# A change to a kernel

A Trainium2 kernel in raw Bass for eight cores. Each change is traced through the code before it is run; then its result is given, and at the end why.

## The inputs

From the reference program:

~~~python
D_MODEL = 2048
BATCH = 1
SEQ = 256
DEPTH = 1
CHUNK = 64
N_META = 16
MIX_DIM = D_MODEL
MLA_HEADS = 8
D_NOPE = 128
D_ROPE = 64
D_QK = D_NOPE + D_ROPE
D_V = 128
Q_RANK = 384
KV_RANK = 512
ROPE_THETA = 10000.0
ATTN_DIM = MLA_HEADS * D_V
Q_BLOCK = 128
CONV_DIM = MIX_DIM - ATTN_DIM
CONV_WIDTH = 3
IN_DIM = Q_RANK + KV_RANK + D_ROPE + 3 * CONV_DIM
PEER_HEADS = 8
N_KEYS = 128
N_EXPERTS = N_KEYS * N_KEYS
D_KEY = 256
D_HALF = D_KEY // 2
PEER_TOPK = 16
PEER_BLOCK = 128
DEEPNORM_ALPHA = (2.0 * DEPTH) ** 0.25
DEEPNORM_BETA = (8.0 * DEPTH) ** -0.25
EPS = 1e-5
NEG_INF = -1e30
kernel_name = "hybrid_mla_shortconv_peer_deepnorm"
_drawn_inputs = setup_inputs
def setup_inputs(seed: int = 0) -> dict:
    key = jax.random.key(seed)
    ks = jax.random.split(key, 24)
    f32 = jnp.float32
    def nrm(k, shape, scale):
        return jax.random.normal(k, shape, f32) * scale
    def gain(k, shape):
        return 1.0 + 0.02 * jax.random.normal(k, shape, f32)
    return {
        "x": nrm(ks[0], (BATCH, SEQ, D_MODEL), 1.0),
        "meta_tokens": nrm(ks[1], (N_META, D_MODEL), 1.0),
        "ln0_g": gain(ks[2], (D_MODEL,)),
        "ln0_b": nrm(ks[3], (D_MODEL,), 0.02),
        "w_in": nrm(ks[4], (DEPTH, D_MODEL, IN_DIM), D_MODEL ** -0.5),
        "q_norm_g": gain(ks[5], (DEPTH, Q_RANK)),
        "kv_norm_g": gain(ks[6], (DEPTH, KV_RANK)),
        "w_uq": nrm(ks[7], (DEPTH, Q_RANK, MLA_HEADS * D_QK), Q_RANK ** -0.5),
        "w_ukv": nrm(ks[8], (DEPTH, KV_RANK, MLA_HEADS * (D_NOPE + D_V)), KV_RANK ** -0.5),
        "conv_w": nrm(ks[9], (DEPTH, CONV_WIDTH, CONV_DIM), CONV_WIDTH ** -0.5),
        "attn_out_g": gain(ks[10], (DEPTH, ATTN_DIM)),
        "conv_out_g": gain(ks[11], (DEPTH, CONV_DIM)),
        "w_o": nrm(ks[12], (DEPTH, MIX_DIM, D_MODEL), MIX_DIM ** -0.5 * DEEPNORM_BETA),
        "ln1_g": gain(ks[13], (DEPTH, D_MODEL)),
        "ln1_b": nrm(ks[14], (DEPTH, D_MODEL), 0.02),
        "peer_w_query": nrm(ks[15], (DEPTH, D_MODEL, PEER_HEADS * D_KEY), D_MODEL ** -0.5),
        "peer_sub_keys": nrm(ks[16], (DEPTH, 2, N_KEYS, D_HALF), D_HALF ** -0.5),
        "peer_u": nrm(ks[17], (DEPTH, N_EXPERTS, D_MODEL), D_MODEL ** -0.5),
        "peer_v": nrm(ks[18], (DEPTH, N_EXPERTS, D_MODEL), DEEPNORM_BETA),
        "ln2_g": gain(ks[19], (DEPTH, D_MODEL)),
        "ln2_b": nrm(ks[20], (DEPTH, D_MODEL), 0.02),
    }
def setup_inputs(seed=0):
    import zlib
    import numpy as np
    out = dict(_drawn_inputs(seed))
    spreads = {}
    factors = {}
    for name, (base, spread) in spreads.items():
        noise = np.random.default_rng([zlib.crc32(name.encode()), seed]).standard_normal(out[name].shape)
        drawn = base * np.exp(spread * noise) if base else spread * noise
        out[name] = __import__('jax').numpy.asarray(drawn.astype(out[name].dtype))
    for name, factor in factors.items():
        out[name] = (out[name] * factor).astype(out[name].dtype)
    return out
~~~

## The kernel

This version passes the check below. Parts that the changes do not touch are left out, as marked.

~~~python
from contextlib import ExitStack
import numpy as np
import concourse.bass as bass
from concourse import mybir
ALU = mybir.AluOpType
ACT = mybir.ActivationFunctionType
AX = mybir.AxisListType
F32 = mybir.dt.float32
U32 = mybir.dt.uint32
P = 128
CORES = 8
D = 2048
KT = D // P
SEQ, META = 256, 16
L = META + SEQ
T = SEQ // CORES
J = P // T
W = D // J
PREV = 2
HEADS, D_NOPE, D_ROPE, D_V = 8, 128, 64, 128
HALF = D_ROPE // 2
D_QK = D_NOPE + D_ROPE
Q_RANK, KV_RANK = 384, 512
QT, KVT = Q_RANK // P, KV_RANK // P
HPG = HEADS // J
CONV_DIM = 1024
CT = CONV_DIM // P
CONV_W = 3
CHUNK = 64
OFF_KR = Q_RANK + KV_RANK
OFF_B = OFF_KR + D_ROPE
OFF_C = OFF_B + CONV_DIM
OFF_H = OFF_C + CONV_DIM
PEER_HEADS, N_KEYS, D_HALF, TOPK = 8, 128, 128, 16
BATCHES = PEER_HEADS // J
TILES = BATCHES * TOPK
ALPHA = 2.0 ** 0.25
EPS = 1e-5
SCALE = float(D_QK) ** -0.5
NEG = -2.0 ** 100
THETA = 10000.0
KEY_TILES = [(0, P), (P, P), (2 * P, META)]
KV_W = KV_RANK + D_ROPE + Q_RANK
RING = 15
BN = 6
class Columns:
    def __init__(self, *fields):
        self.at, self.width = {}, 0
        for name, n in fields:
            self.at[name] = (self.width, n)
            self.width += n
    def cut(self, array, name, parts=P):
        lo, n = self.at[name]
        return array[0:parts, lo:lo + n]
EARLY = Columns(("ident", P), ("same_token", P), ("block_mask", J), ("ln0_gT", KT), ("ln0_bT", KT),
                ("conv_w", CT * CONV_W), ("conv_g", CT))
ROWS = Columns(("ln0_g", W), ("ln0_b", W), ("kv_g", KV_RANK), ("q_g", Q_RANK), ("attn_g", HPG * D_V), ("mask", L),
               ("ln1_g", W), ("ln1_b", W), ("ln2_g", W), ("ln2_b", W))
MIDDLE = Columns(("key_cos", 3 * HALF), ("key_sin", 3 * HALF), ("q_cos", HALF), ("q_sin", HALF),
                 ("iota", TOPK), ("sub_keys", 2 * N_KEYS))
SPREADS = [(lo, min(512, ROWS.width - lo)) for lo in range(0, ROWS.width, 512)]
ROW_PARTS = J * len(SPREADS)
def order_of_tokens(core):
    own = META + core * T
    first = list(range(own - PREV, own + T))
    return first + [p for p in list(range(META, L)) + list(range(META)) if p not in first]
# ... lines 67 to 70 left out
    def tables(positions):
        ang = positions.astype(np.float32)[:, None] * inv[None, :]
        return np.cos(ang), np.sin(ang)
# ... lines 74 to 82 left out
        "mask": np.broadcast_to(mask, (J, L)), "key_cos": key_cos.reshape(P, -1), "key_sin": key_sin.reshape(P, -1),
        "q_cos": q_cos, "q_sin": q_sin, "iota": np.broadcast_to(np.arange(TOPK), (P, TOPK)),
    }
X_ORDER = (2, 0, 1)
STREAM = ([("x", t) for t in X_ORDER]
          + [item for i in range(KT // 2) for item in (("ch", 2 * i), ("ch", 2 * i + 1), ("kvq", i))]
          + [("uq", k) for k in range(QT)] + [("b", k) for k in range(KT // 2)] + [("uk", k) for k in range(2)]
          + [("uv", k) for k in range(2)] + [("wo", k) for k in range(KT)] + [("pq", k) for k in range(KT)])
N_LOADS = len(STREAM)
STREAM += [(kind, g) for g in range(TILES) for kind in ("u", "v")]
PLACE = {item: n for n, item in enumerate(STREAM)}
def build(nc, x_all, early_in, rows_in, middle_in, weights, peer_u, peer_v, out):
    ctx = ExitStack()
    def sb(name, shape, dt=F32):
        return ctx.enter_context(nc.sbuf_tensor(name, shape, dt))
    def sem(name):
        return ctx.enter_context(nc.semaphore(name))
    with ctx:
        ring = sb("ring", [P, RING, D])
        early, middle = sb("early", [P, EARLY.width]), sb("middle", [P, MIDDLE.width])
        rows_sb = sb("rows_sb", [P, ROWS.width])
        hT = sb("hT", [P, KT * L])
        own_h = sb("own_h", [P, W])
        stats, own_stats = sb("stats", [P, 3, J * BN]), sb("own_stats", [P, BN])
        spread_stats = sb("spread_stats", [P, J, BN])
        mv = sb("mv", [P, 4, 2])
        std, rstd = sb("std", [P, 4]), sb("rstd", [P, 1])
        ln0_scale = sb("ln0_scale", [P, 3, 2])
        ones, eps = sb("ones", [P, P]), sb("eps", [P, 1])
        y, tap = sb("y", [P, CT, T]), sb("tap", [P, CT, T])
        square = sb("square", [P, KV_RANK])
        mean_sq = sb("mean_sq", [P, 8])
        rms = sb("rms", [P, 8])
        ckv = sb("ckv", [P, 3, KV_RANK])
# ... lines 117 to 124 left out
        pT, pTm = sb("pT", [P, 2 * HPG * P]), sb("pTm", [META, HPG * P])
        on, mixA = sb("on", [P, HPG, D_V]), sb("mixA", [P, HPG, P])
        bsb, oc, mixC = sb("bsb", [P, CONV_DIM // J]), sb("oc", [P, CT, T]), sb("mixC", [P, CT, T])
        conv_rms = sb("conv_rms", [P, T])
        tv, ti = sb("tv", [P, 2, TOPK]), sb("ti", [P, 2, TOPK], U32)
        tif = sb("tif", [P, 2, TOPK])
        best, bi = sb("best", [P, TOPK]), sb("bi", [P, TOPK], U32)
        bhl, bhlf = sb("bhl", [P, 2, TOPK], U32), sb("bhlf", [P, 2, TOPK])
        key = sb("key", [P, 2, TOPK])
        row_f, rows = sb("row_f", [P, TOPK]), sb("rows", [P, TILES], U32)
        gate, gsum = sb("gate", [P, TOPK]), sb("gsum", [P, 4])
        dot, acted = sb("dot", [P, TILES]), sb("acted", [P, TILES])
        def reuse(buffer, *shapes):
            lo = 0
            for shape in shapes:
                n, names = int(np.prod(shape)), "abc"[:len(shape)]
                yield buffer[:, lo:lo + n].rearrange(f"p ({' '.join(names)}) -> p {' '.join(names)}",
                                                     **dict(zip(names, shape)))
                lo += n
            assert lo <= buffer.shape[1]
        resid, h1, h1_alpha, spread, mixing, sc, sc2, pqT, cand = reuse(
            hT, (W,), (W,), (W,), (J, P), (TILES, T), (2, N_KEYS), (2, N_KEYS), (2, P), (TOPK * TOPK,))
# ... lines 147 to 159 left out
        psum = ctx.enter_context(nc.psum_tensor("psum", [P, 8 * 512], F32))
        ps = [psum[:, b * 512:(b + 1) * 512] for b in range(8)]
        h1_rows = psum[:, 4 * 512:8 * 512]
        ident, same_token = EARLY.cut(early, "ident"), EARLY.cut(early, "same_token")
        landed = [sem(f"landed{s}") for s in range(RING)]
        gathered = [sem(f"gathered{s}") for s in range(RING)]
        early_loaded, rows_loaded, middle_loaded = sem("early_loaded"), sem("rows_loaded"), sem("middle_loaded")
        blocks_made, rows_spread, rows_copied = sem("blocks_made"), sem("rows_spread"), sem("rows_copied")
        used = {kind: sem(f"{kind}_used") for kind in ("ch", "kvq", "uq", "b", "uk", "uv", "wo", "pq", "u", "v")}
        vec_step = sem("vec_step")
        eps_set, var_ready, rooted = sem("eps_set"), sem("var_ready"), sem("rooted")
        ln0_scaled, x_normed_act, x_normed_dve = sem("ln0_scaled"), sem("x_normed_act"), sem("x_normed_dve")
        own_picked, own_ready = sem("own_picked"), sem("own_ready")
        stats_spread, stats_folded = sem("stats_spread"), sem("stats_folded")
# ... lines 174 to 190 left out
                                                                 sem("oc_summed"), sem("mixC_ready"))
        spread_ready = sem("spread_ready")
        h1_ready, h1_turned, h1T_act, h1T_dve, h1_spread = (sem("h1_ready"), sem("h1_turned"), sem("h1T_act"),
                                                            sem("h1T_dve"), sem("h1_spread"))
        pq_copied, pq_turned, pqT_copied, keyed, sc_copied = (sem("pq_copied"), sem("pq_turned"), sem("pqT_copied"),
                                                              sem("keyed"), sem("sc_copied"))
        best_shifted, gate_exped, rows_ready, gated = (sem("best_shifted"), sem("gate_exped"), sem("rows_ready"),
                                                       sem("gated"))
        gelu_done, mixing_ready = sem("gelu_done"), sem("mixing_ready")
        out_ready, stored = sem("out_ready"), sem("stored")
        def slot(kind, k, width=D):
            return ring[:, PLACE[kind, k] % RING, 0:width]
        def wait_landed(eng, kind, k):
            n = PLACE[kind, k]
            if n < N_LOADS:
                eng.wait_ge(landed[n % RING], 16 * (n // RING + 1))
            else:
                loads = len(range(n % RING, N_LOADS, RING))
                eng.wait_ge(gathered[n % RING], 16 * (n // RING + 1 - loads))
        def wait_slot_free(eng, n):
            if n >= RING:
                kind, k = STREAM[n - RING]
                if kind == "x":
                    eng.wait_ge(hT_odd, KT // 2)
                else:
                    eng.wait_ge(used[kind], k + 1)
        spread_banks = (0, 1, 2, 4, 5, 6, 7, 0, 1)
        assert len(spread_banks) == len(SPREADS)
        def ch_part(k, which, g):
            return slot("ch", k).rearrange("p (w g n) -> p w g n", w=2, g=2)[:, which, g]
        def kvq_part(k, lo, n):
            return slot("kvq", k // 2, 2 * KV_W).rearrange("p (k n) -> p k n", k=2)[:, k % 2, lo:lo + n]
        block = ctx.enter_context(nc.Block())
        @block.sync
        def _(sp):
            for n in range(N_LOADS):
                kind, k = STREAM[n]
                wait_slot_free(sp, n)
                if kind == "x":
                    lo, rows_n = KEY_TILES[k]
                    sp.dma_start(ring[0:rows_n, n % RING, :], x_all[lo:lo + rows_n, :]).then_inc(landed[n % RING], 16)
                    if k == X_ORDER[-1]:
                        sp.dma_start(middle[:, :], middle_in[:, :]).then_inc(middle_loaded, 16)
                else:
                    src = weights[kind][k]
                    sp.dma_start(ring[:, n % RING, 0:src.shape[1]], src).then_inc(landed[n % RING], 16)
            sp.wait_ge(out_ready, 1)
            sp.dma_start(out[:, 0:W // 2], resid[:, 0:W // 2]).then_inc(stored, 16)
            sp.wait_ge(stored, 2 * 16)
        @block.gpsimd
        def _(pool):
            pool.wait_ge(early_loaded, 16)
            nc.gpsimd.tensor_copy(row_blocks[:, 0:ROW_PARTS * T].rearrange("p (c t) -> p c t", t=T),
                                  ident[0:ROW_PARTS, 0:ROW_PARTS].unsqueeze(2).to_broadcast([ROW_PARTS, ROW_PARTS, T])
                                  ).then_inc(blocks_made, 1)
            for g in range(TILES):
                if g % TOPK == 0:
                    pool.wait_ge(rows_ready, g // TOPK + 1)
                for kind, table in (("u", peer_u), ("v", peer_v)):
                    n = PLACE[kind, g]
                    wait_slot_free(pool, n)
                    pool.indirect_dma_start(ring[:, n % RING, :], None, table[:, :],
                                            bass.IndirectOffsetOnAxis(ap=rows[:, g:g + 1], axis=0)
                                            ).then_inc(gathered[n % RING], 16)
        @block.tensor
        def _(pe):
            mm = nc.tensor.matmul
            def rows_of(j, n=T):
                return slice(j * n, (j + 1) * n)
            def fold_stats(bank, count):
                pe.wait_ge(stats_spread, count)
                mm(ps[bank][:, 0:J * BN], same_token, spread_stats[:, :, :].rearrange("p j s -> p (j s)"),
                   start=True, stop=True).then_inc(stats_folded, 1)
            def spread_rows(n):
                lo, w = SPREADS[n]
                if spread_banks[n] in spread_banks[:n]:
                    pe.wait_ge(rows_copied, spread_banks.index(spread_banks[n]) + 1)
                mm(ps[spread_banks[n]][:, 0:w], row_blocks[:, n * P:(n + 1) * P], row_chunks[:, 0:w],
                   start=True, stop=True).then_inc(rows_spread, 1)
            pe.wait_ge(early_loaded, 16)
            pe.wait_ge(rows_loaded, 16)
            pe.wait_ge(blocks_made, 1)
# ... lines 273 to 281 left out
            for k in range(KT):
                if k >= 4:
                    pe.wait_ge(hT_even if k % 2 == 0 else hT_odd, (k - 4) // 2 + 1)
                for t, (lo, n) in enumerate(KEY_TILES):
                    last = nc.tensor.transpose(ps[4 + k % 4][:, lo:lo + n], slot("x", t)[0:n, k * P:(k + 1) * P],
                                               ident[0:n, 0:n])
                last.then_inc(h_turned, 1)
            def conv_inputs(k):
                pe.wait_ge(hT_even if k % 2 == 0 else hT_odd, k // 2 + 1)
                wait_landed(pe, "ch", k)
                for which in range(2):
                    for g in range(2):
                        last = mm(ps[which][rows_of(g, 64), :], hT[:, k, 0:64], ch_part(k, which, g),
                                  start=k == 0, stop=k == KT - 1)
                last.then_inc(used["ch"], 1)
            def latent(k):
                wait_landed(pe, "kvq", k // 2)
                for t in range(2):
                    mm(ps[4 + t][:, :], hT[:, k, t * P:(t + 1) * P], kvq_part(k, 0, KV_RANK),
                       start=k == 0, stop=k == KT - 1)
                    last = mm(ps[2][:, t * D_ROPE:(t + 1) * D_ROPE], hT[:, k, t * P:(t + 1) * P],
                              kvq_part(k, KV_RANK, D_ROPE), start=k == 0 and t == 0, stop=k == KT - 1 and t == 1)
                if k == KT - 1:
                    last.then_inc(kv_done, 1)
            def latent_quarters(i):
                first, final = i == 0, i == KT // J - 1
                for what, bank, at, lo, n, tokens in (
                        ("ckv", 6, 0, 0, KV_RANK, slice(L - T, L)),
                        ("q", 7, 0, KV_RANK + D_ROPE, Q_RANK, slice(PREV, PREV + T)),
                        ("kr", 7, Q_RANK, KV_RANK, D_ROPE, slice(L - T, L))):
                    for j in range(J):
                        k = J * i + j
                        last = mm(ps[bank][rows_of(j), at:at + n], hT[:, k, tokens], kvq_part(k, lo, n),
                                  start=first and what != "kr", stop=final and what != "q")
                        if what == "kr" and j % 2 == 1:
                            last.then_inc(used["kvq"], 1)
# ... lines 318 to 328 left out
            def gate_b(i):
                wait_landed(pe, "b", i)
                if i == 0:
                    pe.wait_ge(c_copied, 1)
                w = slot("b", i).rearrange("p (k j n) -> p k j n", k=2, j=J)
                for kk in range(2):
                    k = 2 * i + kk
                    for j in range(J):
                        last = mm(ps[0][rows_of(j), 0:CONV_DIM // J], hT[:, k, PREV:PREV + T], w[:, kk, j],
                                  start=k == 0, stop=k == KT - 1)
                last.then_inc(used["b"], 1)
# ... lines 340 to 437 left out
            def project(n):
                wait_landed(pe, "wo", n)
                for j in range(J):
                    if n < CT:
                        stat = mixC[:, n, :]
                    else:
                        h = n - CT
                        stat = mixA[:, h % HPG, (h // HPG) * T:(h // HPG + 1) * T]
                    last = mm(ps[1][rows_of(j), :], stat, slot("wo", n)[:, j * W:(j + 1) * W],
                              start=False, stop=n == KT - 1)
                last.then_inc(used["wo"], 1)
            pe.wait_ge(av_act, 1)
            pe.wait_ge(av_dve, 1)
            for i in range(HPG):
                for m in range(KVT):
# ... lines 453 to 459 left out
                    if i == HPG - 1 and m % 2 == 1:
                        last.then_inc(used["uv"], 1)
            mm(ps[1][:, :], ident, own_h[:, :], start=True, stop=False)
            pe.wait_ge(mixC_ready, 1)
            project(0)
            project(1)
            pe.wait_ge(o_squared, 1)
            mm(ps[3][:, 0:1], same_token, mean_sq[:, 4:5], start=True, stop=True).then_inc(o_summed, 1)
            project(2)
            project(3)
            pe.wait_ge(o_normed, 1)
            for i in range(HPG):
                last = nc.tensor.transpose(ps[3][:, P + i * P:P + (i + 1) * P], on[:, i, :], ident)
            last.then_inc(o_turned, 1)
            for n in range(4, CT):
                project(n)
            pe.wait_ge(mixA_ready, 1)
            for n in range(CT, KT):
                project(n)
            fold_stats(3, 1)
            pe.wait_ge(h1_ready, 1)
            for m in range(J):
                last = nc.tensor.transpose(ps[2 + m // 2][:, (m % 2) * P:(m % 2 + 1) * P], h1[:, m * P:(m + 1) * P],
                                           ident)
            last.then_inc(h1_turned, 1)
            def query(n):
                wait_landed(pe, "pq", n)
                batch, i = n // (KT // 2), n % (KT // 2)
                w = slot("pq", n).rearrange("p (k j n) -> p k j n", k=2, j=J)
                for kk in range(2):
                    k = 2 * i + kk
                    for j in range(J):
                        last = mm(ps[batch][rows_of(j), 0:2 * D_HALF], h1T[:, k % J, (k // J) * T:(k // J + 1) * T],
                                  w[:, kk, j], start=k == 0, stop=k == KT - 1)
                last.then_inc(used["pq"], 1)
            def turn_query(batch):
                pe.wait_ge(pq_copied, batch + 1)
                if batch:
                    pe.wait_ge(sc_copied, batch)
                for c in range(2):
                    last = nc.tensor.transpose(ps[3][:, c * P:(c + 1) * P], pq[:, c * D_HALF:(c + 1) * D_HALF], ident)
                last.then_inc(pq_turned, 1)
            def score_keys(batch):
                pe.wait_ge(pqT_copied, batch + 1)
                sub = MIDDLE.cut(middle, "sub_keys")
                for c in range(2):
                    last = mm(ps[3][:, (2 + c) * P:(3 + c) * P], pqT[:, c, :], sub[:, c * N_KEYS:(c + 1) * N_KEYS],
                              start=True, stop=True)
                last.then_inc(keyed, 1)
# ... lines 509 to 514 left out
            score_keys(0)
            pe.wait_ge(spread_ready, 1)
            for j in range(J):
                last = mm(ps[4 + j][:, :], spread[:, j, :], h1, start=True, stop=True)
            last.then_inc(h1_spread, 1)
            for n in range(KT // 2 + 1, KT):
                query(n)
            turn_query(1)
            score_keys(1)
            mm(ps[0][:, :], ident, h1_alpha, start=True, stop=False)
            for g in range(TILES):
                pe.wait_ge(mixing_ready, g + 1)
                wait_landed(pe, "v", g)
                for j in range(J):
                    last = mm(ps[0][rows_of(j), :], mixing[:, g, :], slot("v", g)[:, j * W:(j + 1) * W],
                              start=False, stop=g == TILES - 1)
                last.then_inc(used["v"], 1)
            fold_stats(3, 2)
        @block.scalar
        def _(act):
            act.dma_start(early[:, :], early_in[:, :]).then_inc(early_loaded, 16)
            act.dma_start(row_chunks[:, :], rows_in[:, :]).then_inc(rows_loaded, 16)
            def copy_rows(n):
                lo, w = SPREADS[n]
                act.wait_ge(rows_spread, n + 1)
                nc.scalar.copy(rows_sb[:, lo:lo + w], ps[spread_banks[n]][:, 0:w]).then_inc(rows_copied, 1)
            def root(o, mean_square, scale=1.0):
                nc.scalar.activation(o, mean_square, ACT.Sqrt, scale=scale, bias=eps[0:o.shape[0], :]
                                     ).then_inc(rooted, 1)
            def deviation(norm, col, parts=P):
                act.wait_ge(var_ready, norm)
                root(std[0:parts, col:col + 1], mv[0:parts, col, 1:2])
            act.wait_ge(eps_set, 1)
# ... lines 548 to 557 left out
            for k in range(0, KT, 2):
                act.wait_ge(h_turned, k + 1)
                nc.scalar.activation(hT[:, k, :], ps[4 + k % 4][:, 0:L], ACT.Identity, scale=g0[:, k:k + 1],
                                     bias=b0[:, k:k + 1]).then_inc(hT_even, 1)
            def mean_square(src, dim, col, done, parts=P):
                nc.scalar.activation(square[0:parts, 0:src.shape[-1]], src, ACT.Square, scale=float(dim) ** -0.5,
                                     accum_out=mean_sq[0:parts, col:col + 1]).then_inc(done, 1)
            act.wait_ge(used["kvq"], KT // 2)
            nc.scalar.copy(q_part, ps[7][:, 0:Q_RANK + D_ROPE]).then_inc(q_parted, 1)
            nc.scalar.copy(csb, ps[0][:, :]).then_inc(c_copied, 1)
# ... lines 568 to 610 left out
            def queries(batch):
                act.wait_ge(used["pq"], (batch + 1) * KT // 2)
                if batch:
                    act.wait_ge(pq_turned, batch)
                nc.scalar.copy(pq[:, :], ps[batch][:, 0:2 * D_HALF]).then_inc(pq_copied, 1)
                act.wait_ge(pq_turned, batch + 1)
                if batch:
                    act.wait_ge(keyed, batch)
                nc.scalar.copy(pqT, ps[3][:, 0:2 * P].rearrange("p (c n) -> p c n", c=2)
                               ).then_inc(pqT_copied, 1)
            def softmax_gate(batch):
                act.wait_ge(best_shifted, batch + 1)
                nc.scalar.activation(gate[:, :], best[:, :], ACT.Exp, bias=gsum[:, 0:1], scale=1.0,
                                     accum_out=gsum[:, 1:2]).then_inc(gate_exped, 1)
# ... lines 625 to 628 left out
            for g in range(TILES):
                act.wait_ge(used["u"], g + 1)
                nc.scalar.activation(acted[:, g:g + 1], dot[:, g:g + 1], ACT.Gelu).then_inc(gelu_done, 1)
                act.wait_ge(gelu_done, g + 1)
                if g % TOPK == 0:
                    act.wait_ge(gated, g // TOPK + 1)
                nc.scalar.activation(mixing[:, g, :], mixing[:, g, :], ACT.Copy, scale=acted[:, g:g + 1]
                                     ).then_inc(mixing_ready, 1)
            deviation(5, 3)
            act.wait_ge(out_ready, 2)
            act.dma_start(out[:, W // 2:], resid[:, W // 2:]).then_inc(stored, 16)
        @block.vector
        def _(dve):
            steps = [0]
            def step(ins):
                steps[0] += 1
                ins.then_inc(vec_step, 1)
            def settle():
                dve.wait_ge(vec_step, steps[0])
            def link(ins):
                step(ins)
                settle()
            roots = [0]
            def rooted_next():
                roots[0] += 1
                dve.wait_ge(rooted, roots[0])
            def block_stats(src):
                link(nc.vector.bn_stats(own_stats[:, :], src))
                mask = EARLY.cut(early, "block_mask")
                shape = [P, J, BN]
                nc.vector.tensor_tensor(spread_stats[:, :, :], own_stats[:, :].unsqueeze(1).to_broadcast(shape),
                                        mask.unsqueeze(2).to_broadcast(shape), ALU.mult).then_inc(stats_spread, 1)
            def block_norm(o, src, g, b, bank, count, done, pieces=1):
                dve.wait_ge(stats_folded, count)
                nc.vector.bn_aggr(mv[:, 3, :], ps[bank][:, 0:J * BN]).then_inc(var_ready, 1)
                dve.wait_ge(var_ready, 3 + count)
                cuts = [slice(n * W // pieces, (n + 1) * W // pieces) for n in range(pieces)]
                step(nc.vector.scalar_tensor_tensor(out=resid, in0=src, scalar=mv[:, 3, 0:1], in1=g,
                                                    op0=ALU.subtract, op1=ALU.mult))
                rooted_next()
                link(nc.vector.reciprocal(rstd[:, :], std[:, 3:4]))
                for cut in cuts:
                    nc.vector.scalar_tensor_tensor(out=o[:, cut], in0=resid[:, cut], scalar=rstd[:, 0:1], in1=b[:, cut],
                                                   op0=ALU.mult, op1=ALU.add).then_inc(done, 1)
            def row_stats(t):
                n = KEY_TILES[t][1]
                wait_landed(dve, "x", t)
                for c in range(J):
                    step(nc.vector.bn_stats(stats[0:n, t, c * BN:(c + 1) * BN],
                                            slot("x", t)[0:n, c * 512:(c + 1) * 512]))
                settle()
                nc.vector.bn_aggr(mv[0:n, t, :], stats[0:n, t, :]).then_inc(var_ready, 1)
            def row_scale(t):
                n = KEY_TILES[t][1]
                rooted_next()
                link(nc.vector.reciprocal(ln0_scale[0:n, t, 0:1], std[0:n, t:t + 1]))
                if t == 0:
                    nc.vector.tensor_scalar(ln0_scale[:, t, 1:2], mv[:, t, 0:1], ln0_scale[:, t, 0:1], -1.0,
                                            ALU.mult, ALU.mult).then_inc(ln0_scaled, 1)
                else:
                    nc.vector.tensor_scalar(slot("x", t)[0:n], slot("x", t)[0:n], mv[0:n, t, 0:1],
                                            ln0_scale[0:n, t, 0:1], ALU.subtract, ALU.mult).then_inc(x_normed_dve, 1)
            nc.vector.memset(eps[:, :], EPS).then_inc(eps_set, 1)
            nc.vector.memset(ones[:, :], 1.0)
# ... lines 693 to 700 left out
            for k in range(1, KT, 2):
                dve.wait_ge(h_turned, k + 1)
                nc.vector.tensor_scalar(hT[:, k, :], ps[4 + k % 4][:, 0:L], g0[:, k:k + 1], b0[:, k:k + 1],
                                        ALU.mult, ALU.add).then_inc(hT_odd, 1)
            dve.wait_ge(own_picked, 1)
            dve.wait_ge(rows_copied, len(SPREADS))
# ... lines 707 to 725 left out
            def rotate(o, other, src, cos, sin, done):
                lo, hi = slice(0, HALF), slice(HALF, D_ROPE)
                for half, other_half in ((lo, hi), (hi, lo)):
                    step(nc.vector.tensor_tensor(o[..., half], src[..., half], cos, ALU.mult))
                    step(nc.vector.tensor_tensor(other[..., half], src[..., other_half], sin, ALU.mult))
                settle()
                nc.vector.tensor_tensor(o[..., lo], o[..., lo], other[..., lo], ALU.subtract).then_inc(done, 1)
                nc.vector.tensor_tensor(o[..., hi], o[..., hi], other[..., hi], ALU.add).then_inc(done, 1)
            def rotate_keys(t, raw):
                n = KEY_TILES[t][1]
                if t:
                    dve.wait_ge(krot_ready, 2 * t)
                cos, sin = (MIDDLE.cut(middle, name, n)[:, t * HALF:(t + 1) * HALF] for name in ("key_cos", "key_sin"))
                rotate(krot[0:n, t, :], rope_a[0:n, :], raw, cos, sin, krot_ready)
            def rms_norm(o, src, col, gain, done, parts=P):
                rooted_next()
                link(nc.vector.reciprocal(rms[0:parts, col:col + 1], rms[0:parts, col:col + 1]))
                nc.vector.scalar_tensor_tensor(out=o, in0=src, scalar=rms[0:parts, col:col + 1], in1=gain,
                                               op0=ALU.mult, op1=ALU.mult).then_inc(done, 1)
# ... lines 745 to 771 left out
            nc.vector.tensor_copy(qrT[:, :, :], ps[5][0:D_ROPE, 0:HPG * P].rearrange("p (i n) -> p i n", i=HPG)
                                  ).then_inc(qrT_ready, 1)
            dve.wait_ge(used["uk"], 2)
            nc.vector.tensor_copy(qp[:, 1, :], ps[7][:, :]).then_inc(qp_dve, 1)
            dve.wait_ge(qp_turned, 2)
            nc.vector.tensor_copy(qpT[:, :, P:], ps[7][:, :].rearrange("p (m n) -> p m n", m=KVT)).then_inc(qpT_dve, 1)
            for i in range(HPG):
                dve.wait_ge(scored, i + 1)
                link(nc.vector.tensor_tensor(prob[:, i, :], ps[2 + i][:, 0:L], ROWS.cut(rows_sb, "mask"), ALU.add))
                link(nc.vector.tensor_reduce(smx[:, i, 0:1], prob[:, i, :], AX.X, ALU.max))
                nc.vector.tensor_scalar(smx[:, i, 1:2], smx[:, i, 0:1], -SCALE, None, ALU.mult).then_inc(shifted, 1)
            for i in range(HPG):
                dve.wait_ge(exped, i + 1)
# ... lines 785 to 789 left out
            link(nc.vector.tensor_tensor(oc[:, :, :].rearrange("p (j i) t -> p j i t", i=2), bT,
                                         y[:, :, :].rearrange("p (j i) t -> p j i t", i=2), ALU.mult))
            nc.vector.tensor_tensor(tap[:, :, :], oc[:, :, :], oc[:, :, :], ALU.mult).then_inc(oc_squared, 1)
            dve.wait_ge(p_turned, 1)
            nc.vector.tensor_copy(pTm[:, :], ps[5][0:META, 0:HPG * P]).then_inc(pTm_copied, 1)
# ... lines 795 to 804 left out
            link(nc.vector.reciprocal(rms[:, 4:5], rms[:, 4:5]))
            attn_g = ROWS.cut(rows_sb, "attn_g").rearrange("p (i n) -> p i n", i=HPG)
            nc.vector.scalar_tensor_tensor(out=on[:, :, :], in0=ps[2][:, 0:HPG * D_V].rearrange("p (i n) -> p i n", i=HPG),
                                           scalar=rms[:, 4:5], in1=attn_g, op0=ALU.mult, op1=ALU.mult
                                           ).then_inc(o_normed, 1)
            dve.wait_ge(o_turned, 1)
            nc.vector.tensor_copy(mixA[:, :, :], ps[3][:, P:P + HPG * P].rearrange("p (i n) -> p i n", i=HPG)
                                  ).then_inc(mixA_ready, 1)
            dve.wait_ge(used["wo"], KT)
            block_stats(ps[1][:, :])
            block_norm(h1, ps[1][:, :], ROWS.cut(rows_sb, "ln1_g"), ROWS.cut(rows_sb, "ln1_b"), 3, 1, h1_ready)
            dve.wait_ge(h1_ready, 1)
            nc.vector.tensor_tensor(spread, same_token.unsqueeze(1).to_broadcast([P, J, P]),
                                    EARLY.cut(early, "block_mask").unsqueeze(2).to_broadcast([P, J, P]), ALU.mult)
            nc.vector.tensor_scalar(h1_alpha, h1, ALPHA, None, ALU.mult).then_inc(spread_ready, 1)
            dve.wait_ge(h1_turned, 1)
            nc.vector.tensor_copy(h1T[:, 2:4, :], ps[3][:, 0:2 * P].rearrange("p (m n) -> p m n", m=2)
                                  ).then_inc(h1T_dve, 1)
            def top16(values, indices, src, spare):
                link(nc.vector.max(values[:, 0:8], src))
                step(nc.vector.max_index(indices[:, 0:8], values[:, 0:8], src))
                link(nc.vector.match_replace(spare, values[:, 0:8], src, -3.0e38))
                link(nc.vector.max(values[:, 8:16], spare))
                step(nc.vector.max_index(indices[:, 8:16], values[:, 8:16], spare))
            def pick(batch):
                dve.wait_ge(keyed, batch + 1)
                nc.vector.tensor_copy(sc, ps[3][:, 2 * P:4 * P].rearrange("p (c n) -> p c n", c=2)
                                      ).then_inc(sc_copied, 1)
                dve.wait_ge(sc_copied, batch + 1)
                for c in range(2):
                    top16(tv[:, c, :], ti[:, c, :], sc[:, c, :], sc2[:, c, :])
# ... lines 836 to 841 left out
                if batch:
                    dve.wait_ge(gated, batch)
                top16(best[:, :], bi[:, :], cand, cand2)
                settle()
                nc.vector.tensor_scalar(gsum[:, 0:1], best[:, 0:1], -1.0, None, ALU.mult).then_inc(best_shifted, 1)
                step(nc.vector.tensor_scalar(bhl[:, 0, :], bi[:, :], 4, None, ALU.logical_shift_right))
                link(nc.vector.tensor_scalar(bhl[:, 1, :], bi[:, :], TOPK - 1, None, ALU.bitwise_and))
# ... lines 849 to 852 left out
                                             bhlf[:, :, :].rearrange("p c k -> p (c k)").unsqueeze(2).to_broadcast(pairs),
                                             ALU.is_equal))
                for c in range(2):
                    step(nc.vector.tensor_tensor(hot[:, c], hot[:, c], tif[:, c, :].unsqueeze(1).to_broadcast(grid),
                                                 ALU.mult))
                settle()
                link(nc.vector.tensor_reduce(key[:, :, :], hot[:, :, :, :], AX.X, ALU.add))
                link(nc.vector.scalar_tensor_tensor(out=row_f[:, :], in0=key[:, 0, :], scalar=float(N_KEYS),
                                                    in1=key[:, 1, :], op0=ALU.mult, op1=ALU.add))
                nc.vector.tensor_copy(rows[:, batch * TOPK:(batch + 1) * TOPK], row_f[:, :]).then_inc(rows_ready, 1)
                dve.wait_ge(gate_exped, batch + 1)
                link(nc.vector.reciprocal(gsum[:, 2:3], gsum[:, 1:2]))
                link(nc.vector.tensor_scalar(gate[:, :], gate[:, :], gsum[:, 2:3], None, ALU.mult))
                shape = [P, TOPK, T]
                nc.vector.tensor_tensor(mixing[:, batch * TOPK:(batch + 1) * TOPK, :],
                                        same_token[:, 0:T].unsqueeze(1).to_broadcast(shape),
                                        gate[:, :].unsqueeze(2).to_broadcast(shape), ALU.mult).then_inc(gated, 1)
            pick(0)
            pick(1)
            dve.wait_ge(h1_spread, 1)
            for g in range(TILES):
                wait_landed(dve, "u", g)
                nc.vector.scalar_tensor_tensor(out=slot("u", g), in0=slot("u", g), scalar=1.0, in1=h1_rows,
                                               op0=ALU.mult, op1=ALU.mult, accum_out=dot[:, g:g + 1]
                                               ).then_inc(used["u"], 1)
            dve.wait_ge(used["v"], TILES)
            block_stats(ps[0][:, :])
            block_norm(resid, ps[0][:, :], ROWS.cut(rows_sb, "ln2_g"), ROWS.cut(rows_sb, "ln2_b"), 3, 2, out_ready,
                       pieces=2)
def kernel(**inputs):
    import concourse.bacc as bacc
    from concourse.bass_utils import run_bass_kernel_spmd
    a = {name: np.asarray(v) for name, v in inputs.items()}
    w_in, w_uq, w_ukv, w_o, w_pq = (a[n][0] for n in ("w_in", "w_uq", "w_ukv", "w_o", "peer_w_query"))
    def joined(table, names, parts):
        return np.ascontiguousarray(np.concatenate([np.asarray(table[n], np.float32).reshape(parts, -1)
                                                    for n in names], axis=1))
    def everywhere(v):
        return np.broadcast_to(v, (J, v.size))
    def row_chunks(rows):
        padded = np.zeros((J, len(SPREADS), 512), np.float32)
        for c, (lo, w) in enumerate(SPREADS):
            padded[:, c, 0:w] = rows[:, lo:lo + w]
        return np.ascontiguousarray(padded.transpose(1, 0, 2).reshape(ROW_PARTS, 512))
    def k_pairs(w):
        return w.reshape(KT // 2, 2, P, -1).transpose(0, 2, 1, 3).reshape(KT // 2, P, -1)
    kv_cols = np.concatenate([w_in[:, Q_RANK:OFF_KR], w_in[:, OFF_KR:OFF_B], w_in[:, 0:Q_RANK]], axis=1)
    heads = w_ukv.reshape(KV_RANK, HEADS, D_NOPE + D_V)
    uk = heads[:, :, :D_NOPE].transpose(2, 1, 0).reshape(P, 2, -1).transpose(1, 0, 2)
    uv = heads[:, :, D_NOPE:].reshape(2, 2, P, HEADS * D_V).transpose(0, 2, 1, 3).reshape(2, P, -1)
    weights = {
        "ch": w_in[:, OFF_C:].reshape(KT, P, -1), "kvq": k_pairs(kv_cols), "uq": w_uq.reshape(QT, P, -1),
        "b": k_pairs(w_in[:, OFF_B:OFF_C]), "uk": uk, "uv": uv,
        "wo": np.concatenate([w_o[HEADS * D_V:], w_o[:HEADS * D_V]]).reshape(KT, P, -1),
        "pq": np.concatenate([k_pairs(w_pq[:, b * D // 2:(b + 1) * D // 2]) for b in range(BATCHES)]),
    }
    params = {
        "ln0_gT": a["ln0_g"].reshape(KT, P).T, "ln0_bT": a["ln0_b"].reshape(KT, P).T,
        "conv_w": a["conv_w"][0].reshape(CONV_W * CT, P).T, "conv_g": a["conv_out_g"][0].reshape(CT, P).T,
        "kv_g": everywhere(a["kv_norm_g"][0]), "q_g": everywhere(a["q_norm_g"][0]), "attn_g": a["attn_out_g"][0],
        "sub_keys": a["peer_sub_keys"][0].transpose(2, 0, 1), "ln0_g": a["ln0_g"], "ln0_b": a["ln0_b"],
        "ln1_g": a["ln1_g"][0], "ln1_b": a["ln1_b"][0], "ln2_g": a["ln2_g"][0], "ln2_b": a["ln2_b"][0],
    }
    shared = {f"w_{n}": np.ascontiguousarray(w) for n, w in weights.items()}
    shared.update(peer_u=np.ascontiguousarray(a["peer_u"][0]), peer_v=np.ascontiguousarray(a["peer_v"][0]))
    positions = np.concatenate([a["meta_tokens"], a["x"][0]], axis=0)
    maps = []
    for core in range(CORES):
        known = {**constants(core), **params}
        maps.append({
            "x_all": np.ascontiguousarray(positions[order_of_tokens(core)]),
            "early": joined(known, EARLY.at, P), "middle": joined(known, MIDDLE.at, P),
            "rows": row_chunks(joined(known, ROWS.at, J)),
            **shared,
        })
    nc = bacc.Bacc("TRN2", target_bir_lowering=False, num_devices=CORES)
    ap = {n: nc.dram_tensor(f"in_{n}", v.shape, F32, kind="ExternalInput").ap() for n, v in maps[0].items()}
    out = nc.dram_tensor("out", (P, W), F32, kind="ExternalOutput").ap()
    build(nc, ap["x_all"], ap["early"], ap["rows"], ap["middle"],
          {n: ap[f"w_{n}"] for n in weights}, ap["peer_u"], ap["peer_v"], out)
    maps = [{f"in_{n}": v for n, v in m.items()} for m in maps]
    results = run_bass_kernel_spmd(nc, maps, core_ids=list(range(CORES))).results
    parts = [np.asarray(r["out"]).reshape(J, T, W).transpose(1, 0, 2).reshape(T, D) for r in results]
    return np.concatenate(parts, axis=0)[None]
~~~

## The check

Each version is built for the chip and then run in the instruction-level simulator with its race detector on. The run must end, and the outputs must be finite and agree with the reference within bounds. A version can fail by a data race, a semaphore race, a deadlock, NaN or inf, wrong values, a read of memory that it has not written, or a refusal by the build. The simulator fills memory that was never written with NaN and refuses most reads of bytes that still belong to an earlier tile.

## Change 1, to the kernel above

~~~diff
--- before.py
+++ after.py
@@ -43,6 +43,7 @@
 KV_W = KV_RANK + D_ROPE + Q_RANK
 RING = 15
 BN = 6
+HALF_W = W // 2
 class Columns:
     def __init__(self, *fields):
         self.at, self.width = {}, 0
@@ -89,7 +90,7 @@
           + [("uq", k) for k in range(QT)] + [("b", k) for k in range(KT // 2)] + [("uk", k) for k in range(2)]
           + [("uv", k) for k in range(2)] + [("wo", k) for k in range(KT)] + [("pq", k) for k in range(KT)])
 N_LOADS = len(STREAM)
-STREAM += [(kind, g) for g in range(TILES) for kind in ("u", "v")]
+STREAM += [("u", g) for g in range(TILES)] + [("v", g) for g in range(TILES)]
 PLACE = {item: n for n, item in enumerate(STREAM)}
 def build(nc, x_all, early_in, rows_in, middle_in, weights, peer_u, peer_v, out):
     ctx = ExitStack()
@@ -103,8 +104,8 @@
         rows_sb = sb("rows_sb", [P, ROWS.width])
         hT = sb("hT", [P, KT * L])
         own_h = sb("own_h", [P, W])
-        stats, own_stats = sb("stats", [P, 3, J * BN]), sb("own_stats", [P, BN])
-        spread_stats = sb("spread_stats", [P, J, BN])
+        stats, own_stats = sb("stats", [P, 3, J * BN]), sb("own_stats", [P, 2 * BN])
+        spread_stats = sb("spread_stats", [P, J * 2 * BN])
         mv = sb("mv", [P, 4, 2])
         std, rstd = sb("std", [P, 4]), sb("rstd", [P, 1])
         ln0_scale = sb("ln0_scale", [P, 3, 2])
@@ -131,7 +132,7 @@
         best, bi = sb("best", [P, TOPK]), sb("bi", [P, TOPK], U32)
         bhl, bhlf = sb("bhl", [P, 2, TOPK], U32), sb("bhlf", [P, 2, TOPK])
         key = sb("key", [P, 2, TOPK])
-        row_f, rows = sb("row_f", [P, TOPK]), sb("rows", [P, TILES], U32)
+        row_f, rows, last_rows = sb("row_f", [P, TOPK]), sb("rows", [P, TILES], U32), sb("last_rows", [P, 2], U32)
         gate, gsum = sb("gate", [P, TOPK]), sb("gsum", [P, 4])
         dot, acted = sb("dot", [P, TILES]), sb("acted", [P, TILES])
         def reuse(buffer, *shapes):
@@ -197,6 +198,7 @@
         best_shifted, gate_exped, rows_ready, gated = (sem("best_shifted"), sem("gate_exped"), sem("rows_ready"),
                                                        sem("gated"))
         gelu_done, mixing_ready = sem("gelu_done"), sem("mixing_ready")
+        first_half_landed, first_half_done = sem("first_half_landed"), sem("first_half_done")
         out_ready, stored = sem("out_ready"), sem("stored")
         def slot(kind, k, width=D):
             return ring[:, PLACE[kind, k] % RING, 0:width]
@@ -243,24 +245,30 @@
             nc.gpsimd.tensor_copy(row_blocks[:, 0:ROW_PARTS * T].rearrange("p (c t) -> p c t", t=T),
                                   ident[0:ROW_PARTS, 0:ROW_PARTS].unsqueeze(2).to_broadcast([ROW_PARTS, ROW_PARTS, T])
                                   ).then_inc(blocks_made, 1)
-            for g in range(TILES):
-                if g % TOPK == 0:
+            half_rows = peer_v.rearrange("e (h n) -> (e h) n", h=2)
+            for kind, g in STREAM[N_LOADS:]:
+                if kind == "u" and g % TOPK == 0:
                     pool.wait_ge(rows_ready, g // TOPK + 1)
-                for kind, table in (("u", peer_u), ("v", peer_v)):
-                    n = PLACE[kind, g]
-                    wait_slot_free(pool, n)
+                n, table = PLACE[kind, g], peer_u if kind == "u" else peer_v
+                wait_slot_free(pool, n)
+                if (kind, g) != ("v", TILES - 1):
                     pool.indirect_dma_start(ring[:, n % RING, :], None, table[:, :],
                                             bass.IndirectOffsetOnAxis(ap=rows[:, g:g + 1], axis=0)
                                             ).then_inc(gathered[n % RING], 16)
+                else:
+                    for h in range(2):
+                        pool.indirect_dma_start(ring[:, n % RING, h * D // 2:(h + 1) * D // 2], None, half_rows,
+                                                bass.IndirectOffsetOnAxis(ap=last_rows[:, h:h + 1], axis=0)
+                                                ).then_inc(gathered[n % RING] if h else first_half_landed, 16)
         @block.tensor
         def _(pe):
             mm = nc.tensor.matmul
             def rows_of(j, n=T):
                 return slice(j * n, (j + 1) * n)
-            def fold_stats(bank, count):
+            def fold_stats(bank, count, width):
                 pe.wait_ge(stats_spread, count)
-                mm(ps[bank][:, 0:J * BN], same_token, spread_stats[:, :, :].rearrange("p j s -> p (j s)"),
-                   start=True, stop=True).then_inc(stats_folded, 1)
+                mm(ps[bank][:, 0:width], same_token, spread_stats[:, 0:width], start=True, stop=True
+                   ).then_inc(stats_folded, 1)
             def spread_rows(n):
                 lo, w = SPREADS[n]
                 if spread_banks[n] in spread_banks[:n]:
@@ -476,7 +484,7 @@
             pe.wait_ge(mixA_ready, 1)
             for n in range(CT, KT):
                 project(n)
-            fold_stats(3, 1)
+            fold_stats(3, 1, J * BN)
             pe.wait_ge(h1_ready, 1)
             for m in range(J):
                 last = nc.tensor.transpose(ps[2 + m // 2][:, (m % 2) * P:(m % 2 + 1) * P], h1[:, m * P:(m + 1) * P],
@@ -522,14 +530,26 @@
             turn_query(1)
             score_keys(1)
             mm(ps[0][:, :], ident, h1_alpha, start=True, stop=False)
-            for g in range(TILES):
+            halves = ps[0].rearrange("p (h n) -> p h n", h=2)
+            def v_part(g):
+                return slot("v", g).rearrange("p (h j n) -> p j h n", h=2, j=J)
+            for g in range(TILES - 1):
                 pe.wait_ge(mixing_ready, g + 1)
                 wait_landed(pe, "v", g)
                 for j in range(J):
-                    last = mm(ps[0][rows_of(j), :], mixing[:, g, :], slot("v", g)[:, j * W:(j + 1) * W],
-                              start=False, stop=g == TILES - 1)
+                    last = mm(halves[rows_of(j)], mixing[:, g, :], v_part(g)[:, j], start=False, stop=False)
                 last.then_inc(used["v"], 1)
-            fold_stats(3, 2)
+            g = TILES - 1
+            pe.wait_ge(mixing_ready, g + 1)
+            pe.wait_ge(first_half_landed, 16)
+            for j in range(J):
+                last = mm(ps[0][rows_of(j), 0:HALF_W], mixing[:, g, :], v_part(g)[:, j, 0], start=False, stop=True)
+            last.then_inc(first_half_done, 1)
+            wait_landed(pe, "v", g)
+            for j in range(J):
+                last = mm(ps[0][rows_of(j), HALF_W:W], mixing[:, g, :], v_part(g)[:, j, 1], start=False, stop=True)
+            last.then_inc(used["v"], 1)
+            fold_stats(3, 2, J * 2 * BN)
         @block.scalar
         def _(act):
             act.dma_start(early[:, :], early_in[:, :]).then_inc(early_loaded, 16)
@@ -652,15 +672,15 @@
             def rooted_next():
                 roots[0] += 1
                 dve.wait_ge(rooted, roots[0])
-            def block_stats(src):
-                link(nc.vector.bn_stats(own_stats[:, :], src))
+            def spread_own(width):
                 mask = EARLY.cut(early, "block_mask")
-                shape = [P, J, BN]
-                nc.vector.tensor_tensor(spread_stats[:, :, :], own_stats[:, :].unsqueeze(1).to_broadcast(shape),
+                shape = [P, J, width]
+                nc.vector.tensor_tensor(spread_stats[:, 0:J * width].rearrange("p (j s) -> p j s", j=J),
+                                        own_stats[:, 0:width].unsqueeze(1).to_broadcast(shape),
                                         mask.unsqueeze(2).to_broadcast(shape), ALU.mult).then_inc(stats_spread, 1)
-            def block_norm(o, src, g, b, bank, count, done, pieces=1):
+            def block_norm(o, src, g, b, bank, count, done, width, pieces=1):
                 dve.wait_ge(stats_folded, count)
-                nc.vector.bn_aggr(mv[:, 3, :], ps[bank][:, 0:J * BN]).then_inc(var_ready, 1)
+                nc.vector.bn_aggr(mv[:, 3, :], ps[bank][:, 0:J * width]).then_inc(var_ready, 1)
                 dve.wait_ge(var_ready, 3 + count)
                 cuts = [slice(n * W // pieces, (n + 1) * W // pieces) for n in range(pieces)]
                 step(nc.vector.scalar_tensor_tensor(out=resid, in0=src, scalar=mv[:, 3, 0:1], in1=g,
@@ -811,8 +831,9 @@
             nc.vector.tensor_copy(mixA[:, :, :], ps[3][:, P:P + HPG * P].rearrange("p (i n) -> p i n", i=HPG)
                                   ).then_inc(mixA_ready, 1)
             dve.wait_ge(used["wo"], KT)
-            block_stats(ps[1][:, :])
-            block_norm(h1, ps[1][:, :], ROWS.cut(rows_sb, "ln1_g"), ROWS.cut(rows_sb, "ln1_b"), 3, 1, h1_ready)
+            link(nc.vector.bn_stats(own_stats[:, 0:BN], ps[1][:, :]))
+            spread_own(BN)
+            block_norm(h1, ps[1][:, :], ROWS.cut(rows_sb, "ln1_g"), ROWS.cut(rows_sb, "ln1_b"), 3, 1, h1_ready, BN)
             dve.wait_ge(h1_ready, 1)
             nc.vector.tensor_tensor(spread, same_token.unsqueeze(1).to_broadcast([P, J, P]),
                                     EARLY.cut(early, "block_mask").unsqueeze(2).to_broadcast([P, J, P]), ALU.mult)
@@ -859,6 +880,11 @@
                 link(nc.vector.tensor_reduce(key[:, :, :], hot[:, :, :, :], AX.X, ALU.add))
                 link(nc.vector.scalar_tensor_tensor(out=row_f[:, :], in0=key[:, 0, :], scalar=float(N_KEYS),
                                                     in1=key[:, 1, :], op0=ALU.mult, op1=ALU.add))
+                if batch == BATCHES - 1:
+                    for h in range(2):
+                        step(nc.vector.tensor_scalar(last_rows[:, h:h + 1], row_f[:, TOPK - 1:TOPK], 2.0, float(h),
+                                                     ALU.mult, ALU.add))
+                    settle()
                 nc.vector.tensor_copy(rows[:, batch * TOPK:(batch + 1) * TOPK], row_f[:, :]).then_inc(rows_ready, 1)
                 dve.wait_ge(gate_exped, batch + 1)
                 link(nc.vector.reciprocal(gsum[:, 2:3], gsum[:, 1:2]))
@@ -875,10 +901,13 @@
                 nc.vector.scalar_tensor_tensor(out=slot("u", g), in0=slot("u", g), scalar=1.0, in1=h1_rows,
                                                op0=ALU.mult, op1=ALU.mult, accum_out=dot[:, g:g + 1]
                                                ).then_inc(used["u"], 1)
+            dve.wait_ge(first_half_done, 1)
+            step(nc.vector.bn_stats(own_stats[:, 0:BN], ps[0][:, 0:HALF_W]))
             dve.wait_ge(used["v"], TILES)
-            block_stats(ps[0][:, :])
+            link(nc.vector.bn_stats(own_stats[:, BN:2 * BN], ps[0][:, HALF_W:W]))
+            spread_own(2 * BN)
             block_norm(resid, ps[0][:, :], ROWS.cut(rows_sb, "ln2_g"), ROWS.cut(rows_sb, "ln2_b"), 3, 2, out_ready,
-                       pieces=2)
+                       2 * BN, pieces=2)
 def kernel(**inputs):
     import concourse.bacc as bacc
     from concourse.bass_utils import run_bass_kernel_spmd
@@ -914,7 +943,8 @@
         "ln1_g": a["ln1_g"][0], "ln1_b": a["ln1_b"][0], "ln2_g": a["ln2_g"][0], "ln2_b": a["ln2_b"][0],
     }
     shared = {f"w_{n}": np.ascontiguousarray(w) for n, w in weights.items()}
-    shared.update(peer_u=np.ascontiguousarray(a["peer_u"][0]), peer_v=np.ascontiguousarray(a["peer_v"][0]))
+    halves_first = a["peer_v"][0].reshape(-1, J, 2, HALF_W).transpose(0, 2, 1, 3).reshape(-1, D)
+    shared.update(peer_u=np.ascontiguousarray(a["peer_u"][0]), peer_v=np.ascontiguousarray(halves_first))
     positions = np.concatenate([a["meta_tokens"], a["x"][0]], axis=0)
     maps = []
     for core in range(CORES):
~~~

### Trace

1. The hunks, in order.
- `HALF_W` = 256.
- `STREAM`: the gathers become u0..u31, then v0..v31. This moves `PLACE`, ring slots and `gathered` counts.
- `own_stats` grows to [P, 12] and `spread_stats` to a flat [P, 48]. New `last_rows` is [P, 2] U32.
- New semaphores: `first_half_landed`, `first_half_done`.
- Pool loop: follows `STREAM`. v31 becomes two gathers from `half_rows` into the two halves of its slot.
- `fold_stats` takes a width.
- PE tail: v0..v30 use `halves` and `v_part`. v31 is split by columns of bank 0.
- `block_stats` becomes `spread_own(width)`; `block_norm` takes a width; the first call site is adapted.
- `pick(1)` writes `last_rows`.
- DVE tail: one `bn_stats` per half of bank 0.
- Host: `peer_v` columns are reordered.

2. Ring arithmetic. `N_LOADS` = 3+24+3+8+2+2+16+16 = 74, so u_g sits at n = 74+g and v_g at 106+g. u0 waits for STREAM[59], which is pq1, and u14 for pq15. u15 (n = 89) waits for `used["u"]` >= 1. v0 (n = 106, slot 1) waits for STREAM[91] = u17, so `used["u"]` >= 18. v14 (n = 120) waits for u31, count 32. v15 waits for v0, count 1. v31 (n = 137, slot 2) waits for STREAM[122] = v16, count 17. Every count names the last reader of the slot's previous tenant.

3. Can the new order deadlock? Pool stops at u15 until DVE finishes u0, which follows `pick(1)`. `pick(1)` needs `keyed` and the gate exponent, neither of which needs a gather beyond those issued. At u16 Pool waits for `rows_ready` 2, which is already given by then. PE needs `mixing_ready`, which comes from ACT after `used["u"]`. DVE runs all 32 u tiles without needing v. v15 onward needs PE to consume v0, whose operands are ready. No cycle exists; the chain ends at v31.

4. Landing counts. For v31, slot 2 had loads n = 2, 17, 32, 47, 62, so `loads` = 5 and the target is 16*(9+1-5) = 80. Gathers on `gathered[2]` are n = 77, 92, 107, 122 and the second half of 137: five, giving 80. The first half increments `first_half_landed` instead, awaited at 16. Two in-flight gathers therefore never share a semaphore. The previous gather of each slot was awaited by the consumer whose use frees the slot. Closed.

5. Indices of the halves. `half_rows` turns [16384, 2048] into [32768, 1024], so expert e becomes rows 2e and 2e+1. `last_rows[:, h]` = 2*row_f[:, 15] + h, and column 15 of batch 1 is g = 31. `row_f` was linked before the read, the values are below 2^24, and `settle()` precedes the copy that increments `rows_ready`. Pool waited for `rows_ready` 2 at u16, long before v31. The written bytes are those read. Both destinations lie inside the slot at 0:1024 and 1024:2048. The source is a view of a contiguous table, so the row pitch is 1024 elements.

6. Column order. The host reshapes a row as (j, h, n) and stores (h, j, n). `v_part(g)[:, j]` is [P, 2, 256] with steps 1024 and 1, and `halves[rows_of(j)]` is [32, 2, 256]; h*256+n is the original column inside block j. The last tile uses `v_part(g)[:, j, 0]` into 0:256 and `[:, j, 1]` into 256:512. The first gather fills exactly the h = 0 part for all j. The values agree with the old product.

7. Accumulation bits. `mm(ps[0][:, :], ident, h1_alpha, start=True, stop=False)` sets the bits over the whole bank and all four quadrants. All later writes have `start=False`, including the two halves, so they add. `stop=True` on the first half has no observable effect on hardware, by the Trainium skill's PSUM page. Sums stay right.

8. Statistics. `bn_stats` on 256 columns writes one 6-wide record for each half. `spread_own(12)` fills 48 columns and `same_token` folds them into ps[3][:, 0:48]. `bn_aggr` sees eight records of each token, where it saw four. With width 6 the LN1 path touches 0:24, as before. `spread_stats` is rewritten only after DVE waited for `stats_folded` 1. The first half's `bn_stats` is a `step`; the second's `link` settles both, since `settle` waits for all steps. `spread_own(2 * BN)` then reads finished bytes. `used["v"]` gets 31+1 = 32, which DVE waits for. Closed.

9. The overlap itself. PE side:
`last.then_inc(first_half_done, 1)`
`wait_landed(pe, "v", g)`
`last = mm(ps[0][rows_of(j), HALF_W:W], ...)`
DVE side:
`dve.wait_ge(first_half_done, 1)`
`step(nc.vector.bn_stats(own_stats[:, 0:BN], ps[0][:, 0:HALF_W]))`
Does anything keep the DVE read of bank 0 apart from the second-half writes to bank 0? `ps[0]` is psum[:, 0:512], 2 KiB, so both column ranges are one bank. The DVE read covers all 128 partitions, and the four matmuls cover 0-31, 32-63, 64-95 and 96-127. So each shares a quadrant with the read.

10. Looking for an edge. PE after `first_half_done` waits only for `gathered[2]` >= 80, which comes from Pool's second gather. That gather is issued right behind the first, with no wait on DVE between them. DVE's `vec_step` increment is awaited by DVE only. In the other direction, DVE waits for `used["v"]` 32 only after issuing the first `bn_stats`. So the matmuls and the read are unordered in both directions.

11. Do disjoint columns excuse it? The Trainium skill's PSUM page says two engines on one bank and quadrant at once collide even at disjoint columns, that the hardware does not arbitrate, that a colliding reader mostly gets wrong data, and that guarding must go by bank and quadrant rather than by address. The bytes do not overlap, so a purely byte-based check would miss it, but a bank conflict counts as a race here. The second gather may land while DVE is still reading, or late enough to be harmless; a detector that goes by ordering needs no luck.

12. Contrast with the printed sharing of bank 3: `score_keys` writes 256:512 only after `pqT_copied`, and `turn_query(1)` waits for `sc_copied`. There, disjoint columns are still guarded by a semaphore. The new tail lacks such a guard.

13. Remaining places. The second `bn_stats` follows `used["v"]` 32, so PE has finished with bank 0. `fold_stats(3, 2, 48)` writes bank 3, whose last reader `sc_copied` 2 lies in DVE order well before `stats_spread` 2. Growth in SBUF is about 130 bytes. The omitted parts of `pick` do not bear on the tail.

14. Forecast. Ring order, counts, indices, layout and statistics all hold. The one fault is the unguarded bank 0 access by DVE during PE's second-half matmuls, expected as a PSUM bank conflict at the very end. The remaining doubt is whether the detector judges by bank or by bytes; in the latter case the values come out right.

Verdict before the run: it fails with a data race (chance of passing: 27 in 100).

### Result

The version failed with a data race.

~~~text
PsumBankConflict: PSUM bank conflict (core 0): PE WRITE(psum) and the earlier DVE READ(psum) both use PSUM bank 0, partitions 0-31, and nothing orders them: the earlier instruction is DVE instruction #205 and engine PE is only synchronized with DVE instructions through #204.
Prior Instruction I-2078 : DVE BNStats wait:S[first_half_done]>=1 out=[dt.float32@own_stats_set:[[12, 128], [1, 6]]] in=[dt.float32@psum_set:[[4096, 128], [1, 256]]]  update:S[vec_step]++1
Current Instruction I-1452 :  PE Matmult wait:S[gathered2]>=80 out=[dt.float32@psum_set+256:[[4096, 32], [1, 256]]] in=[dt.float32@ring_set+5120:[[30720, 128], [1, 256]], dt.float32@hT_set+3040:[[4352, 128], [1, 32]]] start_tensor_calc=False stop_tensor_calc=True tile_size=(128, 32) tile_position=(0, 0) 
~~~

## Trying a fix

Steps 9 to 11 found this. I-2078 is the first-half `bn_stats`, DVE #205; I-1452 is the second-half matmul after `gathered2` >= 80, offset 256, bank 0, partitions 0-31. PE knows DVE only through #204, so it must wait for that read.

~~~diff
--- before.py
+++ after.py
@@ -200,4 +200,5 @@
         gelu_done, mixing_ready = sem("gelu_done"), sem("mixing_ready")
         first_half_landed, first_half_done = sem("first_half_landed"), sem("first_half_done")
+        first_half_read = sem("first_half_read")
         out_ready, stored = sem("out_ready"), sem("stored")
         def slot(kind, k, width=D):
@@ -547,4 +548,5 @@
             last.then_inc(first_half_done, 1)
             wait_landed(pe, "v", g)
+            pe.wait_ge(first_half_read, 1)
             for j in range(J):
                 last = mm(ps[0][rows_of(j), HALF_W:W], mixing[:, g, :], v_part(g)[:, j, 1], start=False, stop=True)
@@ -903,5 +905,6 @@
                                                ).then_inc(used["u"], 1)
             dve.wait_ge(first_half_done, 1)
-            step(nc.vector.bn_stats(own_stats[:, 0:BN], ps[0][:, 0:HALF_W]))
+            nc.vector.bn_stats(own_stats[:, 0:BN], ps[0][:, 0:HALF_W]).then_inc(first_half_read, 1)
+            dve.wait_ge(first_half_read, 1)
             dve.wait_ge(used["v"], TILES)
             link(nc.vector.bn_stats(own_stats[:, BN:2 * BN], ps[0][:, HALF_W:W]))
~~~

PE now issues the second-half matmuls only after the DVE read of bank 0 completes, while the second gather can still land during that read. No cycle arises: the read needs only `first_half_done`. DVE waits for `first_half_read` itself, so `spread_own` reads finished bytes although this `bn_stats` no longer counts in `vec_step`. One more semaphore is used. A fault in the later eight-record statistics could still show, but steps 8 and 13 hold. Chance of passing: 91 in 100.

The patched version stopped with an error in the simulator.

~~~text
RuntimeError: I-1453: start=False matmul into psum outside an open accumulation group in that PSUM bank (none started, already stopped, or the data belongs to another group): missing start=True?
~~~

### A second try, on top of the first

The bank conflict is gone; a fault that it hid now shows. I-1453 is likely the second-half matmul that was I-1452, moved by the added wait. The `start=True` matmul with `h1_alpha` opens one group over bank 0. In the last tile, the change gives the first-half matmuls `stop=True`, closing that group in all four quadrants. The matmul into `HALF_W:W` then has `start=False` with no open group. `start=True` there would discard the sum; `stop=False` before it would leave the `bn_stats` reading an open group. The halves need separate groups. Bank 1 is free: `turn_query(1)` awaited `pq_copied` 2. Keeping the second half there from its `h1_alpha` term onward gives each half its own start and stop, and makes the PE wait for `first_half_read` needless.

~~~diff
--- before.py
+++ after.py
@@ -531,6 +531,6 @@
             turn_query(1)
             score_keys(1)
-            mm(ps[0][:, :], ident, h1_alpha, start=True, stop=False)
-            halves = ps[0].rearrange("p (h n) -> p h n", h=2)
+            for h in range(2):
+                mm(ps[h][:, 0:HALF_W], ident, h1_alpha[:, h * HALF_W:(h + 1) * HALF_W], start=True, stop=False)
             def v_part(g):
                 return slot("v", g).rearrange("p (h j n) -> p j h n", h=2, j=J)
@@ -539,5 +539,7 @@
                 wait_landed(pe, "v", g)
                 for j in range(J):
-                    last = mm(halves[rows_of(j)], mixing[:, g, :], v_part(g)[:, j], start=False, stop=False)
+                    for h in range(2):
+                        last = mm(ps[h][rows_of(j), 0:HALF_W], mixing[:, g, :], v_part(g)[:, j, h],
+                                  start=False, stop=False)
                 last.then_inc(used["v"], 1)
             g = TILES - 1
@@ -548,7 +550,6 @@
             last.then_inc(first_half_done, 1)
             wait_landed(pe, "v", g)
-            pe.wait_ge(first_half_read, 1)
             for j in range(J):
-                last = mm(ps[0][rows_of(j), HALF_W:W], mixing[:, g, :], v_part(g)[:, j, 1], start=False, stop=True)
+                last = mm(ps[1][rows_of(j), 0:HALF_W], mixing[:, g, :], v_part(g)[:, j, 1], start=False, stop=True)
             last.then_inc(used["v"], 1)
             fold_stats(3, 2, J * 2 * BN)
@@ -686,6 +687,9 @@
                 dve.wait_ge(var_ready, 3 + count)
                 cuts = [slice(n * W // pieces, (n + 1) * W // pieces) for n in range(pieces)]
-                step(nc.vector.scalar_tensor_tensor(out=resid, in0=src, scalar=mv[:, 3, 0:1], in1=g,
-                                                    op0=ALU.subtract, op1=ALU.mult))
+                n = W // len(src)
+                for i, part in enumerate(src):
+                    step(nc.vector.scalar_tensor_tensor(out=resid[:, i * n:(i + 1) * n], in0=part,
+                                                        scalar=mv[:, 3, 0:1], in1=g[:, i * n:(i + 1) * n],
+                                                        op0=ALU.subtract, op1=ALU.mult))
                 rooted_next()
                 link(nc.vector.reciprocal(rstd[:, :], std[:, 3:4]))
@@ -836,5 +840,5 @@
             link(nc.vector.bn_stats(own_stats[:, 0:BN], ps[1][:, :]))
             spread_own(BN)
-            block_norm(h1, ps[1][:, :], ROWS.cut(rows_sb, "ln1_g"), ROWS.cut(rows_sb, "ln1_b"), 3, 1, h1_ready, BN)
+            block_norm(h1, [ps[1][:, :]], ROWS.cut(rows_sb, "ln1_g"), ROWS.cut(rows_sb, "ln1_b"), 3, 1, h1_ready, BN)
             dve.wait_ge(h1_ready, 1)
             nc.vector.tensor_tensor(spread, same_token.unsqueeze(1).to_broadcast([P, J, P]),
@@ -908,7 +912,8 @@
             dve.wait_ge(first_half_read, 1)
             dve.wait_ge(used["v"], TILES)
-            link(nc.vector.bn_stats(own_stats[:, BN:2 * BN], ps[0][:, HALF_W:W]))
+            link(nc.vector.bn_stats(own_stats[:, BN:2 * BN], ps[1][:, 0:HALF_W]))
             spread_own(2 * BN)
-            block_norm(resid, ps[0][:, :], ROWS.cut(rows_sb, "ln2_g"), ROWS.cut(rows_sb, "ln2_b"), 3, 2, out_ready,
+            block_norm(resid, [ps[h][:, 0:HALF_W] for h in range(2)], ROWS.cut(rows_sb, "ln2_g"),
+                       ROWS.cut(rows_sb, "ln2_b"), 3, 2, out_ready,
                        2 * BN, pieces=2)
 def kernel(**inputs):
~~~

Each bank now holds one group with its own start and final stop, and the first-half read touches a bank that PE no longer writes. `used["v"]` still reaches 32 after both halves. The new risks are bank 1's earlier readers, which `h1_ready` and `pq_copied` order before it, and `block_norm` taking a list. Its two parts cover columns 0:512 and are settled before `rstd` is used. The eight-record statistics remain unproven by a run. Chance of passing: 90 in 100.

The patched version passed the check.

The run confirms that separate banks clear both messages, and the eight-record statistics pass; it was not run on a chip. The patch cures the fault and keeps the overlap, at the price of bank 1 and eight matmuls instead of four for each of v0 to v30. "The halves need separate groups" is more than the runs show: one group with `stop=False` on the first half was not tried. `first_half_read` now only replaces `vec_step` within DVE.

## Why change 1 failed

The deciding rule, from the PSUM skill page and the first message, goes by bank and 32-partition quadrant, not by columns. In the first kernel DVE read the v sum only after `used["v"]` reached TILES, when PE had finished with that bank.

The second run showed a further fault, in the simulator's account of groups: in this kernel a matmul with `start=False` needs an accumulation group still open in its bank and quadrant. Before the change, `stop=g == TILES - 1` closed each quadrant with its last write, so none followed the stop.

A chip would be harmed by the first fault whenever the read and the writes overlap in time: the page gives `PSUM_COLLISION` and mostly wrong data for the reader, even at disjoint columns. The early stop would not harm it, since the page gives `last_mm` no observable effect. Not run on a chip.

The trace in hindsight. Steps 9 to 11 decided it and hold. The recounts agree: 74 loads, v31 at 137 in slot 2, target 80, 48 columns of statistics, 128 bytes of growth against "about 130".

Step 7 weighed `stop=True` on the first half for hardware alone. The simulator refuses the `start=False` matmuls that follow it, so step 14's "The one fault" left out a second one, hidden by the first. Its "in the latter case the values come out right" is false as well: a check by bytes alone would have let the run go on to that refusal.

Step 10's "awaited by DVE only" for `vec_step` rested partly on left-out lines; the message bears it out for PE. The doubt in step 14, bank or bytes, is settled: the detector judges by bank. The patched version keeps the ring order, the split gather, the indices and the column layout, so the simulator found no fault in those.

To carry over. When a change lets one engine access part of a PSUM tile while another engine may still access a different part, as VectorE's read and TensorE's writes do here, compare bank and 32-partition quadrant rather than columns. Where they coincide, look for a semaphore that orders the two, or for separate banks. Where one group is finished in parts, check also, for the simulator, that no `start=False` matmul of that group follows the `stop=True` that closed it in the same bank and quadrant.
